# A change to a kernel

A Trainium2 kernel in Tile for eight cores. Each change is traced through the code before it is run; then its result is given, and at the end why.

## The inputs

From the reference program:

~~~python
D_MODEL = 1024
BATCH = 1
SEQ = 256
DEPTH = 1
HEAD_DIM = 64
NSA_KV_GROUPS = 2
NSA_HEADS = (D_MODEL // 2) // HEAD_DIM
NSA_HPG = NSA_HEADS // NSA_KV_GROUPS
NSA_WIDTH = NSA_HEADS * HEAD_DIM
NSA_BRANCHES = 3
CMP_BLOCK = 32
CMP_STRIDE = 16
CMP_HIDDEN = 256
SEL_BLOCK = 64
SEL_TOPN = 16
WINDOW = 512
DIFF_QK_DIM = 64
DIFF_V_DIM = 2 * DIFF_QK_DIM
DIFF_HEADS = (D_MODEL - NSA_WIDTH) // DIFF_V_DIM
DIFF_WIDTH = DIFF_HEADS * DIFF_V_DIM
MIX_WIDTH = NSA_WIDTH + DIFF_WIDTH
N_ATTN_HEADS = NSA_HEADS + DIFF_HEADS
OFF_NSA_KV = NSA_WIDTH
OFF_NSA_GATE = OFF_NSA_KV + NSA_BRANCHES * 2 * NSA_KV_GROUPS * HEAD_DIM
OFF_DIFF_Q = OFF_NSA_GATE + NSA_HEADS * NSA_BRANCHES
OFF_DIFF_K = OFF_DIFF_Q + DIFF_HEADS * 2 * DIFF_QK_DIM
OFF_DIFF_V = OFF_DIFF_K + DIFF_HEADS * 2 * DIFF_QK_DIM
IN_COLS = OFF_DIFF_V + DIFF_WIDTH
REL_BUCKETS = 32
REL_MAX_DIST = 128
PEER_HEADS = 8
PEER_NKEYS = 128
PEER_EXPERTS = PEER_NKEYS ** 2
PEER_TOPK = 16
PEER_QDIM = 256
QBLOCK = 128
def setup_float32(seed: int = 0) -> dict:
    key = jax.random.key(0)
    ks = jax.random.split(key, 22)
    f32 = jnp.float32
    L, D = DEPTH, D_MODEL
    def nrm(k, shape, sd):
        return sd * jax.random.normal(k, shape, f32)
    return {
        'x': nrm(ks[0], (BATCH, SEQ, D), 1.0),
        'c': nrm(ks[1], (BATCH, D), 1.0),
        'rel_bias': nrm(ks[2], (REL_BUCKETS, N_ATTN_HEADS), 0.5),
        'ada_w': nrm(ks[3], (L, D, 6 * D), 0.5 * D ** -0.5),
        'ada_b': nrm(ks[4], (L, 6 * D), 0.02),
        'norm1_g': 1.0 + nrm(ks[5], (L, D), 0.02),
        'norm2_g': 1.0 + nrm(ks[6], (L, D), 0.02),
        'w_in': nrm(ks[7], (L, D, IN_COLS), D ** -0.5),
        'w_out': nrm(ks[8], (L, MIX_WIDTH, D), MIX_WIDTH ** -0.5),
        'cmp_pos': nrm(ks[9], (L, 2, CMP_BLOCK, HEAD_DIM), 0.02),
        'cmp_w1': nrm(ks[10], (L, 2, CMP_BLOCK * HEAD_DIM, CMP_HIDDEN), (CMP_BLOCK * HEAD_DIM) ** -0.5),
        'cmp_w2': nrm(ks[11], (L, 2, CMP_HIDDEN, HEAD_DIM), CMP_HIDDEN ** -0.5),
        'lam_q1': nrm(ks[12], (L, DIFF_QK_DIM), 0.1),
        'lam_k1': nrm(ks[13], (L, DIFF_QK_DIM), 0.1),
        'lam_q2': nrm(ks[14], (L, DIFF_QK_DIM), 0.1),
        'lam_k2': nrm(ks[15], (L, DIFF_QK_DIM), 0.1),
        'diff_subln_g': 1.0 + nrm(ks[16], (L, DIFF_V_DIM), 0.02),
        'peer_wq': nrm(ks[17], (L, D, PEER_HEADS * PEER_QDIM), D ** -0.5),
        'peer_sub_keys': nrm(ks[18], (L, 2, PEER_NKEYS, PEER_QDIM // 2), (PEER_QDIM // 2) ** -0.5),
        'peer_u': nrm(ks[19], (L, PEER_EXPERTS, D), D ** -0.5),
        'peer_v': nrm(ks[20], (L, PEER_EXPERTS, D), 1.0),
        'final_g': 1.0 + nrm(ks[21], (D,), 0.02),
    }
def setup_float32(seed=0):
    import zlib
    import numpy as np
    out = dict(_drawn_inputs(seed))
    spreads = {}
    factors = {'norm1_g': 4.566,
     'cmp_pos': 22.009,
     'lam_q1': 2.972,
     'lam_q2': 21.916,
     'diff_subln_g': 19.554,
     'final_g': 7.544,
     'norm2_g': 3.745}
    for name, (base, spread) in spreads.items():
        noise = np.random.default_rng([zlib.crc32(name.encode()), seed]).standard_normal(out[name].shape)
        drawn = base * np.exp(spread * noise) if base else spread * noise
        out[name] = __import__('jax').numpy.asarray(drawn.astype(out[name].dtype))
    for name, factor in factors.items():
        out[name] = (out[name] * factor).astype(out[name].dtype)
    return out
def setup_inputs():
    return {k: jnp.asarray(v).astype(jnp.bfloat16) for k, v in setup_float32(0).items()}
~~~

## The kernel

This version passes the check below. Parts that the changes do not touch are left out, as marked.

~~~python
import math
import ml_dtypes
import numpy as np
import concourse.bass as bass
from concourse import mybir
A = mybir.AluOpType
F = mybir.ActivationFunctionType
X = mybir.AxisListType.X
BF = mybir.dt.bfloat16
F32 = mybir.dt.float32
I32 = mybir.dt.int32
CORES = ("core_a", "core_b", "hbm")
NEG = -1e30
def input_shard_spec():
    return {
        "c": (None, CORES),
        "ada_w": (None, CORES, None),
        "peer_u": (None, CORES, None),
        "peer_v": (None, CORES, None),
    }
def _consts():
    c = np.zeros((128, 128 * 4 + 2 + 512), np.float32)
# ... lines 23 to 35 left out
def _codes():
    t = [(a << 4) | b for a in range(2) for b in range(16)]
    t += [(a << 4) | b for a in (2, 3) for b in range(5)]
    t += [(a << 4) | b for a in range(4, 16) for b in range(3)]
    row = np.concatenate([np.arange(128), np.arange(128), np.array(t)]).astype(np.int32)
    return np.broadcast_to(row, (128, row.size)).copy()
LAM_INIT = 0.8 - 0.6 * math.exp(-0.3 * 0)
def kernel(tc, ins, outs):
    with tc.manual_schedule():
        _body(tc, ins, outs[0])
def _body(tc, ins, out):
    nc = tc.nc
    V, S, G, T, SY = nc.vector, nc.scalar, nc.gpsimd, nc.tensor, nc.sync
    mm = T.matmul
    cst = nc.inline_tensor(_consts(), name="cst")
    cstu = nc.inline_tensor(_codes(), name="cstu")
    gate = nc.dram_tensor("gate", [16, 1], F32)
    gateb = nc.dram_tensor("gateb", [16, 1], BF)
    dd = nc.dram_tensor("dtoep", [12, 512], BF)
    with tc.sbuf_pool(name="sb", bufs=1) as sb, tc.psum_pool(name="pa", bufs=4) as pa, tc.psum_pool(
        name="pb", bufs=2
    ) as pb, tc.psum_pool(name="pt", bufs=2) as ptp, tc.sbuf_pool(name="unp", bufs=2) as unp:
        def st(shape, dt, name, tag=None):
            return sb.tile(shape, dt, name=name, tag=tag or name)
        def PA(shape=(128, 512), dt=F32):
            return pa.tile(list(shape), dt, name="pa")
        def PB(shape=(128, 512), dt=F32):
            return pb.tile(list(shape), dt, name="pb")
        def PT(shape=(128, 1024), dt=BF):
            return ptp.tile(list(shape), dt, name="pt")
        cs = st([128, 514 + 512], BF, "cs")
        ccol = st([128, 1], BF, "ccol")
        xn = st([128, 2, 1024], BF, "xn", "xn")
# ... lines 69 to 71 left out
        S.dma_start(out=cs[:, 0:514], in_=cst[:, 0:514])
        SY.dma_start(out=ccol[:], in_=ins["c"].rearrange("o p -> p o"))
        xv = ins["x"].rearrange("o (j p) d -> p (o j) d", p=128)
        SY.dma_start(out=xn[:, 0], in_=xv[:, 0])
        SY.dma_start(out=ada1[:], in_=ins["ada_w"][0, :, 0:2048])
        SY.dma_start(out=xn[:, 1], in_=xv[:, 1])
        S.preload_act_table_set("natural_log_exp_and_others")
        S.dma_start(out=relx[0:32, :], in_=ins["rel_bias"][:, :])
        S.dma_start(out=cs[:, 514:1026], in_=cst[:, 514:1026])
        pid = SY.partition_id()
        pidG = G.partition_id()
        pidS = S.partition_id()
        ident, anti, iota, ones, vld, Eoh = (
            cs[:, 0:128], cs[:, 128:256], cs[:, 256:384], cs[:, 384:512], cs[:, 512:513], cs[:, 514:1026],
        )
# ... lines 87 to 92 left out
        W = ins["w_in"].rearrange("o (k p) n -> p (o k) n", p=128)
        wa = st([128, 8, 963], BF, "wa", "wa")
# ... lines 95 to 97 left out
        def load_w(dst, n, src):
            SY.dma_start(out=wa[:, :, dst : dst + n], in_=W[:, :, bass.ds(src, n)])
        w1 = st([128, 16, 64], BF, "w1")
        posr = st([16, 128], BF, "posr")
        ada2 = st([128, 4096], BF, "ada2")
        w2 = st([64, 2, 4, 64], BF, "w2")
        xo = st([32, 1024], BF, "xo")
        woN = st([128, 4, 1024], BF, "woN")
        woD = st([128, 4, 1024], BF, "woD")
        wq = st([128, 8, 256], BF, "wq")
        skr = st([128, 2, 128], BF, "skr")
        codes = st([128, 256 + 78], I32, "codes")
        vv = st([128, 16, 1024], BF, "vv")
        U = ins["peer_u"].rearrange("o (n p) d -> p (o n) d", p=128)
        Vd = ins["peer_v"].rearrange("o (n p) d -> p (o n) d", p=128)
        ngate = iter(range(16))
        def hold(ap):
            i = next(ngate)
            SY.dma_start(out=(gate if ap.dtype == F32 else gateb)[i : i + 1, :], in_=ap)
        mod1 = st([128, 8, 16], F32, "mod1")
        mod2 = st([128, 8, 32], F32, "mod2")
        hidA = st([64, 8, 30], BF, "hidA")
        rN = st([128, 8, 32], BF, "rN")
        rD = st([128, 8, 16], BF, "rD")
        H = st([128, 8, 8, 32], BF, "H")
        RT = [st([128, 3, 16], BF, f"RT{j}") for j in range(2)]
        GR = [st([128, 8, 256], BF, f"GR{j}") for j in range(2)]
        rR = [st([128, 8, 128], BF, f"rR{j}") for j in range(2)]
        fin = [st([128, 8, 128], BF, f"fin{j}") for j in range(2)]
        allb = [mod1, mod2, hidA, rN, rD, H, *RT, *GR, *rR, *fin]
        with tc.collective(replica_groups=[list(range(8))], shared_outs=[b[:] for b in allb], sems=len(allb)) as cc:
            sem = iter(cc.sems)
            def xchg(dst, src, **kw):
                s = next(sem)
                n = cc.remote_dma_broadcast_einops(dst, src, remote_sem=s, **kw)
                cc.wait_inc(s, n, acquire=[dst])
# ... lines 134 to 141 left out
            V.reciprocal(ce[:], ce[:])
            sil = st([128, 2], BF, "sil")
            V.tensor_mul(cf[:], ce[:], cf[:])
            V.tensor_copy(sil[:, 0:1], cf[:])
            V.tensor_sub(sil[:, 1:2], cf[:], sil[:, 0:1])
            ss = st([128, 2], F32, "ss")
            junk = st([128, 128], BF, "junk")
            hT = st([128, 8, 256], BF, "hT")
            rstd1 = st([128, 2], F32, "rstd1")
            XP = [PA() for _ in range(4)]
            def rsqrt(dst, src, tmp, scale):
                S.activation(tmp, src, F.Ln, scale=scale, bias=epst[:, 0:1])
                S.activation(dst, tmp, F.Exp, scale=-0.5)
            def xp(k):
                return XP[k // 2][:, (k % 2) * 256 : (k % 2) * 256 + 256]
            def x_half(j):
                S.activation(hT[:, 4 * j : 4 * j + 4].rearrange("p a b -> p (a b)"), xn[:, j], F.Square, accum_out=ss[:, j : j + 1])
                rsqrt(rstd1[:, j : j + 1], ss[:, j : j + 1], ss[:, j : j + 1], 1.0 / 1024)
                dhi = st([128, 128], BF, f"dhi{j}")
                dlo = st([128, 128], BF, f"dlo{j}")
                V.tensor_scalar_mul(dhi[:], ident, rstd1[:, j : j + 1])
                V.scalar_tensor_tensor(out=dlo[:], in0=ident, scalar=rstd1[:, j : j + 1], in1=dhi[:], op0=A.mult, op1=A.subtract)
                return dhi, dlo
            def x_mm(j, d, ks=range(8)):
                for k in ks:
                    for i in range(2):
                        mm(xp(k)[:, j * 128 : (j + 1) * 128], lhsT=xn[:, j, k * 128 : (k + 1) * 128], rhs=d[i][:], start=(i == 0), stop=(i == 1))
            wt = ptp.tile([128, 512], F32, name="pt")
            def warm(n):
                for _ in range(n):
                    mm(wt[:], lhsT=ident, rhs=cs[:, 0:512], start=True, stop=True)
            warm(5)
            d0 = x_half(0)
            x_mm(0, d0, range(4))
            pm = PB()
            for n in range(16):
                mm(pm[:, 2 * n : 2 * n + 2], lhsT=ada1[:, n * 128 : (n + 1) * 128], rhs=sil[:], start=True, stop=True)
            pd = PB()
            mm(pd[0:12, :], lhsT=relx[:], rhs=Eoh[0:33, :], start=True, stop=True)
            dsb = st([12, 512], BF, "dsb")
            m1s = st([128, 16], F32, "m1s")
            V.reduce_sum(m1s[:], pm[:, 0:32].rearrange("p (j h) -> p j h", h=2), axis=X)
            xchg(mod1[:], m1s[:], repeat="R p f -> S p R f")
            x_mm(0, d0, range(4, 8))
            d1 = x_half(1)
            V.tensor_copy(dsb[:], pd[0:12, :])
            G.dma_start(out=dd[:, :], in_=dsb[:])
            bN = st([128, 256], BF, "bN")
            base = dd[bass.ds(pidG, 1), 0:16]
            G.dma_start(out=bN[:], in_=bass.AP(dd, base.offset, [[1, 128], [1, 256]]))
            bD = st([128, 256], BF, "bD")
            base = dd[bass.ds(pidG // 2 + 8, 1), bass.ds((1 - pidG % 2) * 16, 16)]
            G.dma_start(out=bD[:], in_=bass.AP(dd, base.offset, [[32, 8], [1, 16], [1, 256]]))
            lamq = st([128, 4, 64], BF, "lamq")
            for i, n in enumerate(("lam_q1", "lam_k1", "lam_q2", "lam_k2")):
                G.dma_start(out=lamq[:, i, :], in_=ins[n][0, :].partition_broadcast(128))
            pv = PT()
            T.transpose(pv[:, 0:73], vrow[0:73, :], ident[0:73, 0:73])
            vt = st([128, 73], F32, "vt")
            V.tensor_copy(vt[:], pv[:, 0:73])
# ... lines 202 to 206 left out
            x_mm(1, d1)
            warm(4)
            load_w(0, 128, 512 + par * 128)
            hold(m1s[0:1, 0:1])
            SY.dma_start(out=posr[:], in_=ins["cmp_pos"].rearrange("o v (a b) d -> (o v) a (b d)", b=2)[bass.ds(par, 1)].rearrange("v a f -> (v a) f"))
            load_w(128, 64, 768 + g64)
            load_w(192, 64, 1024 + g64)
            SY.dma_start(
                out=w1[:],
                in_=ins["cmp_w1"].rearrange("o v (a p) h -> p (o v) a h", p=128)[:, bass.ds(par, 1), :, bass.ds((pid // 2) * 64, 64)].rearrange("p v a h -> p (v a) h"),
            )
            load_w(256, 64, pid * 64)
            load_w(579, 128, 1816 + d128)
            load_w(707, 128, 1304 + d128)
            load_w(576, 3, 1280 + pid * 3)
            load_w(320, 64, 896 + g64)
            load_w(384, 64, 1152 + g64)
# ... lines 224 to 240 left out
            def xf_(*ks):
                for k in ks:
                    S.activation(xf[:, k], xp(k), F.Identity, scale=a1[:, k : k + 1], bias=shA[:, k : k + 1])
                    if k % 2 == 0:
                        G.tensor_tensor(out=hL[:, k], in0=xf[:, k], in1=hT[:, k], op=A.subtract)
            def proj(c0, n=128, pool=PA, more=False):
                p = pool()
                for k in range(8):
                    mm(p[0:n, 0:256], lhsT=wa[:, k, c0 : c0 + n], rhs=hT[:, k], start=(k == 0), stop=(k == 7 and not more))
                return p
            def proj_lo(p, c0):
                for k in (0, 2, 4, 6, 1, 3, 5, 7):
                    mm(p[:, 0:256], lhsT=wa[:, k, c0 : c0 + 128], rhs=hL[:, k], start=False, stop=(k == 7))
            tok = st([128, 2, 256], BF, "tok")
            p = proj(0, pool=PB)
            S.copy(tok[0:64, 0, :], p[0:64, 0:256])
            V.tensor_copy(tok[64:128, 0, 0:255], p[0:64, 1:256])
            S.copy(tok[0:64, 1, :], p[64:128, 0:256])
            V.tensor_copy(tok[64:128, 1, 0:255], p[64:128, 1:256])
            p = proj(128, pool=PB)
            kT = st([128, 256], BF, "kT")
            S.copy(kT[:], p[:, 0:256])
            xf_(0, 1, 2, 3, 4, 5, 6, 7)
            pp_ = PT()
            T.transpose(pp_[:, 0:16], posr[:], ident[0:16, 0:16])
            posT = st([128, 16], BF, "posT")
            V.tensor_copy(posT[:], pp_[:, 0:16])
            ph = PB()
            for a in range(16):
                mm(ph[0:64, 0:30], lhsT=w1[:, a], rhs=tok[:, :, 2 * a : 2 * a + 225 : 16], start=(a == 0), stop=(a == 15))
            for a in range(16):
                mm(ph[0:64, 32:33], lhsT=w1[:, a], rhs=posT[:, a : a + 1], start=(a == 0), stop=(a == 15))
            p = proj(256, 64, pool=PB)
            qT = st([128, 256], BF, "qT")
            for k in (1, 3):
# ... lines 276 to 282 left out
            V.tensor_scalar(out=hu[:], in0=hu[:], scalar1=0.044715, scalar2=1.0, op0=A.mult, op1=A.add)
            V.tensor_mul(hu[:], hu[:], hx[:])
            V.tensor_scalar_max(hu[:], hu[:], -50.0)
            S.activation(hu[:], hu[:], F.Exp, scale=-2.0 * math.sqrt(2.0 / math.pi))
            V.tensor_scalar_add(hu[:], hu[:], 1.0)
            V.reciprocal(hu[:], hu[:])
            hid = st([64, 30], BF, "hid")
            V.tensor_mul(hid[:], hu[:], hx[:])
            xchg(hidA[:], hid[:], repeat="R p f -> S p R f")
            S.mul(qT[0:64, :], p[0:64, 0:256], 0.125)
            S.mul(qT[64:128, :], p[0:64, 0:256], 0.125)
            pdk = proj(579, 128, PB, True)
            hold(hu[0:1, 0:1])
            un0 = st([128, 2, 1024], BF, "un0", "xn")
            SY.dma_start(out=un0[:], in_=U[:, 0:2])
            SY.dma_start(out=ada2[:], in_=ins["ada_w"][0, :, 2048:6144])
            SY.dma_start(out=xo[:], in_=ins["x"][0, bass.ds(pid * 32, 32), :])
            SY.dma_start(out=woN[:], in_=ins["w_out"][0, 0:512].rearrange("(h p) n -> p h n", p=128))
            SY.dma_start(out=woD[:], in_=ins["w_out"][0, 512:1024].rearrange("(h p) n -> p h n", p=128))
            def maxes(segs, name):
                nm = st([128, len(segs)], F32, name + "m")
                for i, (ap, w) in enumerate(segs):
                    V.tensor_reduce(out=nm[:, i : i + 1], in_=ap, axis=X, op=A.max, negate=True)
                return nm
            def exps(segs, nm, name):
                sm = st([128, len(segs)], F32, name + "s")
                P = []
                for i, (ap, w) in enumerate(segs):
                    pt = st([128, w], BF, f"{name}p{i}")
                    S.activation(pt[:], ap, F.Exp, bias=nm[:, i : i + 1], accum_out=sm[:, i : i + 1])
                    P.append(pt)
                V.reciprocal(sm[:], sm[:])
                return P, sm
            def diag(scal, name):
                d = st([128, 128], BF, name)
                V.tensor_scalar_mul(d[:], ident, scal)
                return d
            def nsa_logits(j):
                w = 128 * (j + 1)
                L = [PA(), PA()]
                for b in range(2):
                    mm(L[b][:, 0:w], lhsT=anti, rhs=bN[:, 128 - 128 * j : 256], start=True, stop=False)
                    mm(L[b][:, 0:w], lhsT=qT[b * 64 : (b + 1) * 64, j * 128 : (j + 1) * 128], rhs=kT[b * 64 : (b + 1) * 64, 0:w], start=False, stop=True)
                return [(L[b][:, 0:w], w) for b in range(2)]
            def nsa_coef(j, sm):
                c = st([128, 2], F32, f"cf{j}")
                V.tensor_mul(c[:], sm[:], gt[:, j, 1:3])
                return [diag(c[:, i : i + 1], f"dn{j}{i}") for i in range(2)]
            def nsa_pt(j, P, dgn):
                pp = PA()
                for b in range(2):
                    for s in range(j + 1):
                        c = b * (j + 1) + s
                        mm(pp[:, c * 128 : (c + 1) * 128], lhsT=P[b][:, s * 128 : (s + 1) * 128], rhs=dgn[b][:], start=True, stop=True)
                pT_ = st([128, 256 * (j + 1)], BF, f"pT{j}")
                S.copy(pT_[:], pp[:, 0 : 256 * (j + 1)])
                return pT_
            def nsa_o(j, pT_):
                for b in range(2):
                    for s in range(j + 1):
                        c = b * (j + 1) + s
                        mm(pN[:, j * 128 : (j + 1) * 128], lhsT=vn[:, s, b * 128 : (b + 1) * 128], rhs=pT_[:, c * 128 : (c + 1) * 128], start=(c == 0), stop=False)
            uT = st([128, 16, 8, 128], BF, "uT")
            un1 = unp.tile([128, 2, 1024], BF, name="un")
            un = [un0[:], un1[:]]
            def u_t(e):
                pu = PT()
                for k in range(8):
                    T.transpose(pu[:, k * 128 : (k + 1) * 128], un[e // 2][:, e % 2, k * 128 : (k + 1) * 128], ident)
                return pu
            def u_e(e, pu, eng):
                dst = uT[:, e].rearrange("p k t -> p (k t)")
                if eng is V:
                    V.tensor_copy(dst, pu[:])
                else:
                    S.copy(dst, pu[:])
            def u_pair(i, ev=None):
                p0, p1 = u_t(2 * i), u_t(2 * i + 1)
                u_e(2 * i, p0, ev or V)
                u_e(2 * i + 1, p1, S)
# ... lines 363 to 387 left out
            kc = st([64, 15], BF, "kc")
            S.copy(kc[:], pk[0:64, bass.ds((pidS // 4) * 15, 15)])
            vc = st([15, 128], BF, "vc")
            for u in range(2):
                S.copy(vc[:, u * 64 : (u + 1) * 64], pk[0:15, bass.ds((pidS // 4) * 64 + 64, 64)])
            lp = st([128, 2, 64], F32, "lp")
            V.tensor_mul(lp[:], lamq[:, 0::2, :], lamq[:, 1::2, :])
            ls = st([128, 2], F32, "ls")
            V.reduce_sum(ls[:], lp[:], axis=X)
            S.activation(ls[:], ls[:], F.Exp)
            nlam = st([128, 1], F32, "nlam")
            V.tensor_sub(nlam[:], ls[:, 1:2], ls[:, 0:1])
            V.tensor_scalar_add(nlam[:], nlam[:], -LAM_INIT)
            LD = [PA(), PA()]
            for m in range(2):
                mm(LD[m][:, 0:256], lhsT=anti, rhs=bD[:], start=True, stop=False)
            for m in range(2):
                mm(LD[m][:, 0:256], lhsT=dqT[m * 64 : (m + 1) * 64].rearrange("p s i -> p (s i)"), rhs=dkT[m * 64 : (m + 1) * 64, :], start=False, stop=True)
            sd = [(LD[m][:, 0:256], 256) for m in range(2)]
            md_ = maxes(sd, "dif")
# ... lines 408 to 410 left out
            for j in range(2):
                p = PA()
                for k in range(8):
                    mm(p[:, 0:259], lhsT=hT[:, k, j * 128 : (j + 1) * 128], rhs=wa[:, k, 320:579], start=(k == 0), stop=(k == 7))
                pvs.append(p)
            PD, smd = exps(sd, md_, "dif")
            V.tensor_mul(smd[:, 1:2], smd[:, 1:2], nlam[:])
            dg = [diag(smd[:, m : m + 1], f"dg{m}") for m in range(2)]
            Lc = PA()
            for j in range(2):
                nb = 7 + 8 * j
                mm(Lc[:, j * 16 : j * 16 + nb], lhsT=anti, rhs=bN[:, 159 - 128 * j : 256 : 16], start=True, stop=False)
                mm(Lc[:, j * 16 : j * 16 + nb], lhsT=qT[0:64, j * 128 : (j + 1) * 128], rhs=kc[:, 0:nb], start=False, stop=True)
            pq = PA()
            for s in range(2):
                for m in range(2):
                    mm(pq[:, s * 128 : (s + 1) * 128], lhsT=PD[m][:, s * 128 : (s + 1) * 128], rhs=dg[m][:], start=(m == 0), stop=(m == 1))
            for j in range(2):
                p = pvs[j]
                V.tensor_scalar_max(gt[:, j], p[:, 256:259], -80.0)
                S.copy(vn[:, j, 256:384], p[:, 128:256])
            S.activation(gt[:], gt[:], F.Exp, scale=-1.0)
            sc = [(Lc[:, j * 16 : j * 16 + 7 + 8 * j], 7 + 8 * j) for j in range(2)]
            pdT = st([128, 256], BF, "pdT")
            V.tensor_copy(pdT[:], pq[:, 0:256])
            mc = maxes(sc, "cm")
            V.tensor_scalar_add(gt[:], gt[:], 1.0)
            V.reciprocal(gt[:], gt[:])
            V.tensor_mul(gt[:, 0, 0:1], gt[:, 0, 0:1], vld)
            pN = PB()
            dg1 = nsa_coef(1, sm1)
            Pc, smc = exps(sc, mc, "cm")
            po = PA()
            for s in range(2):
                mm(po[:, 0:128], lhsT=pdT[:, s * 128 : (s + 1) * 128], rhs=vn[:, s, 256:384], start=(s == 0), stop=(s == 1))
            so = st([128, 1], F32, "so")
            S.activation(junk[:], po[:, 0:128], F.Square, accum_out=so[:])
            rsqrt(so[:], so[:], so[:], 1.0 / 128)
            od = st([128, 128], BF, "od")
            V.tensor_copy(od[:], po[:, 0:128])
            dg0 = nsa_coef(0, sm0)
            dgo = diag(so[:, 0:1], "dgo")
            for j in (0, 1):
                p = pvs[j]
                V.tensor_copy(
                    vn[:, j, 0:256].rearrange("p (b u d) -> p b u d", b=2, u=2),
                    p[:, 0:128].rearrange("p (b d) -> p b d", b=2).unsqueeze(2).to_broadcast([128, 2, 2, 64]),
                )
            pT1 = nsa_pt(1, P1, dg1)
            pz = PA()
            mm(pz[:, 0:128], lhsT=od[:], rhs=dgo[:], start=True, stop=True)
            sD = st([128, 8, 16], BF, "sD")
            V.tensor_scalar_mul(sD[:], pz[:, 0:128].rearrange("p (s i) -> p s i", s=8), subg[:, 0:1])
            xchg(rD[:], sD[:], rearrange="R p S t -> S p R t")
            pT0 = nsa_pt(0, P0, dg0)
            V.tensor_mul(smc[:], smc[:], gt[:, :, 0])
            dgc = [diag(smc[:, j : j + 1], f"dgc{j}") for j in range(2)]
            nsa_o(1, pT1)
            pc_ = PB()
            for j in range(2):
                nb = 7 + 8 * j
                mm(pc_[0:nb, j * 128 : (j + 1) * 128], lhsT=Pc[j][:, 0:nb], rhs=dgc[j][:], start=True, stop=True)
            pTc = st([15, 256], BF, "pTc")
            V.tensor_copy(pTc[0:7, 0:128], pc_[0:7, 0:128])
            V.tensor_copy(pTc[:, 128:256], pc_[0:15, 128:256])
            mm(pN[:, 128:256], lhsT=vc[:, :], rhs=pTc[:, 128:256], start=False, stop=True)
            nsa_o(0, pT0)
            mm(pN[:, 0:128], lhsT=vc[0:7, :], rhs=pTc[0:7, 0:128], start=False, stop=True)
            sN = st([128, 8, 32], BF, "sN")
            S.copy(sN[:].rearrange("p s t -> p (s t)"), pN[:, 0:256])
            xchg(rN[:], sN[:], rearrange="R p S t -> S p R t")
            pm2 = PB()
            for n in range(32):
                mm(pm2[:, 2 * n : 2 * n + 2], lhsT=ada2[:, n * 128 : (n + 1) * 128], rhs=sil[:], start=True, stop=True)
            m2s = st([128, 32], F32, "m2s")
            V.reduce_sum(m2s[:], pm2[:, 0:64].rearrange("p (j h) -> p j h", h=2), axis=X)
            xchg(mod2[:], m2s[:], repeat="R p f -> S p R f")
            pxo = PT()
            for k in range(8):
                T.transpose(pxo[:, k * 32 : (k + 1) * 32], xo[:, k * 128 : (k + 1) * 128], ident[0:32, 0:32])
            xoT = st([128, 8, 32], F32, "xoT")
            V.tensor_copy(xoT[:].rearrange("p k t -> p (k t)"), pxo[:, 0:256])
            u_pair(0)
            def bk(ap, n=32):
                return ap.unsqueeze(2).to_broadcast([128, 8, n])
            def bt(ap, n=32):
                return ap.unsqueeze(1).to_broadcast([128, 8, n])
            unw = st([128, 4, 2, 1024], BF, "unw", "wa")
            un += [unw[:, i] for i in range(4)]
            for i in range(1, 4):
                SY.dma_start(out=un[i], in_=U[:, 2 * i : 2 * i + 2])
            hold(rN[0:1, 0, 0:1])
            SY.dma_start(out=wq[:], in_=ins["peer_wq"].rearrange("o (k p) n -> p (o k) n", p=128)[:, :, bass.ds(pid * 256, 256)])
            SY.dma_start(out=skr[:], in_=ins["peer_sub_keys"].rearrange("o v k d -> k (o v) d"))
            SY.dma_start(out=codes[:], in_=cstu[:, :])
            for i in range(4, 6):
                SY.dma_start(out=un[i], in_=U[:, 2 * i : 2 * i + 2])
            iotaR = st([128, 128, 16], BF, "iotaR", "hT")
            G.tensor_copy(iotaR[:], iota.unsqueeze(2).to_broadcast([128, 128, 16]))
            psk = PT()
            skT = st([128, 2, 128], BF, "skT")
            for p_ in range(2):
                T.transpose(psk[:, p_ * 128 : (p_ + 1) * 128], skr[:, p_], ident)
            V.tensor_copy(skT[:].rearrange("p a b -> p (a b)"), psk[:, 0:256])
            un6 = unp.tile([128, 2, 1024], BF, name="un")
            un7 = st([128, 2, 1024], BF, "un7", "xn")
            un += [un6[:], un7[:]]
            for i in range(6, 8):
                SY.dma_start(out=un[i], in_=U[:, 2 * i : 2 * i + 2])
            rN2 = st([128, 4, 32], BF, "rN2")
            V.tensor_copy(rN2[0:64], rN[0:64, 0::2, :])
            V.tensor_copy(rN2[64:128], rN[64:128, 1::2, :])
            md = st([128, 32], F32, "md")
            V.reduce_sum(md[:], mod2[:].rearrange("p r f -> p f r"), axis=X)
            V.tensor_add(md[:], md[:], bT[:, 16:48])
            gA, shF, gF = md[:, 0:8], md[:, 8:16], md[:, 24:32]
            a2 = st([128, 8], F32, "a2")
            V.tensor_scalar_add(a2[:], md[:, 16:24], 1.0)
            V.tensor_mul(a2[:], a2[:], vt[:, 56:64])
            pw = PB()
            for c in range(8):
                d = pw[:, c * 32 : (c + 1) * 32]
                for h in range(4):
                    mm(d, lhsT=woN[:, h, c * 128 : (c + 1) * 128], rhs=rN2[:, h], start=(h == 0), stop=False)
                for h in range(4):
                    mm(d, lhsT=woD[:, h, c * 128 : (c + 1) * 128], rhs=rD[:, 2 * h : 2 * h + 2].rearrange("p a b -> p (a b)"), start=False, stop=(h == 3))
            u_e(2, u_t(2), S)
            x1 = st([128, 8, 32], F32, "x1")
            V.tensor_mul(x1[:], pw[:, 0:256].rearrange("p (k t) -> p k t", k=8), bk(gA))
            V.tensor_add(x1[:], x1[:], xoT[:])
            def colnorm(xx, name, n):
                sq = st([128, 8, n], BF, name + "q")
                V.tensor_mul(sq[:], xx, xx)
                pn = PB()
                for k in range(8):
                    mm(pn[:, 0:n], lhsT=ones, rhs=sq[:, k], start=(k == 0), stop=(k == 7))
                r = st([128, n], F32, name + "r")
                rsqrt(r[:], pn[:, 0:n], r[:], 1.0 / 1024)
                return r
            r2 = colnorm(x1[:], "n2", 32)
            h2 = st([128, 8, 32], F32, "h2")
            V.tensor_mul(h2[:], x1[:], bk(a2[:]))
            pu3 = u_t(3)
            V.tensor_mul(h2[:], h2[:], bt(r2[:]))
            hs = st([128, 8, 32], BF, "hs")
            V.tensor_add(hs[:], h2[:], bk(shF))
            xchg(H[:], hs[:], repeat="R p k t -> S p R k t")
            u_e(3, pu3, V)
            u_pair(2)
            u_pair(3)
            hold(H[0:1, 7, 7, 31:32])
            for i in range(4):
                SY.dma_start(out=vv[:, 2 * i : 2 * i + 2], in_=Vd[:, 2 * i : 2 * i + 2])
            qp = st([128, 2, 2, 8, 16], BF, "qp")
            for p_ in range(2):
                pq_ = PB()
                for k in range(8):
                    mm(pq_[:, 0:256], lhsT=wq[:, k, p_ * 128 : (p_ + 1) * 128], rhs=H[:, :, k, :], start=(k == 0), stop=(k == 7))
                V.tensor_copy(qp[:, p_].rearrange("p j r i -> p r j i"), pq_[:, 0:256].rearrange("p (r j i) -> p r j i", r=8, j=2))
            act = st([128, 16, 256], BF, "act", "ada2")
            def umm(e2):
                p = PA()
                for i in range(2):
                    for k in range(8):
                        mm(p[:, i * 256 : (i + 1) * 256], lhsT=uT[:, 2 * e2 + i, k], rhs=H[:, :, k, :], start=(k == 0), stop=(k == 7))
                return p
            def gelu(e2, p):
                S.activation(act[:, 2 * e2 : 2 * e2 + 2].rearrange("p a t -> p (a t)"), p[:], F.Gelu_apprx_tanh)
            def uphase(e2):
                gelu(e2, umm(e2))
            iota16 = iota[:, 0:16]
            psb = []
            for j in range(2):
                p = PB()
                for p_ in range(2):
                    mm(p[:, p_ * 128 : (p_ + 1) * 128], lhsT=qp[:, p_, j].rearrange("p r i -> p (r i)"), rhs=skT[:, p_], start=True, stop=True)
                psb.append(p)
            zs = []
            rts_ = []
            def topk(j):
                v16 = st([128, 2, 16], F32, f"v16{j}")
                w_ = st([128, 2, 128], F32, f"w_{j}", ("ada1", "w1")[j])
                w2_ = st([128, 2, 128], F32, f"w2_{j}", ("w2", "xo")[j])
                yield
                V.scalar_tensor_tensor(out=w_[:].rearrange("p a b -> p (a b)").bitcast(I32), in0=psb[j][:, 0:256].bitcast(I32), scalar=-128, in1=codes[:, 0:256], op0=A.bitwise_and, op1=A.bitwise_or)
                for p_ in range(2):
                    yield
                    V.max(out=v16[:, p_, 0:8], in_=w_[:, p_])
                for p_ in range(2):
                    yield
                    V.match_replace(out=w2_[:, p_], in_to_replace=v16[:, p_, 0:8], in_values=w_[:, p_], imm_value=-3e38)
                for p_ in range(2):
                    yield
                    V.max(out=v16[:, p_, 8:16], in_=w2_[:, p_])
                cand = st([128, 78], F32, f"cand{j}")
                for o, a0, na, nb in ((0, 0, 2, 16), (32, 2, 2, 5), (42, 4, 12, 3)):
# ... lines 607 to 613 left out
                yield
                V.scalar_tensor_tensor(out=cand[:].bitcast(I32), in0=cand[:].bitcast(I32), scalar=-256, in1=codes[:, 256:334], op0=A.bitwise_and, op1=A.bitwise_or)
                cw = st([128, 78], F32, f"cw{j}")
                best = st([128, 16], F32, f"best{j}")
# ... lines 618 to 639 left out
                rt = st([128, 3, 16], BF, f"rt{j}")
                zs.append(z)
                oh = st([128, 2, 16, 16], BF, f"oh{j}")
                yield
# ... lines 644 to 647 left out
                with nc.allow_low_precision("small exact integers"):
                    V.reduce_sum(rt[:, 0:2], oh[:], axis=X)
                yield
                V.reciprocal(z[:], z[:])
                yield
                V.tensor_scalar_mul(rt[:, 2], be[:], z[:, 0:1])
                rts_.append(rt)
            def run(*gens):
                live = list(gens)
                while live:
                    for g in list(live):
                        try:
                            next(g)
                        except StopIteration:
                            live.remove(g)
            def steps(g, n):
                for _ in range(n):
                    next(g)
            def send_rt(j, rt):
                prt = PT()
                for q in range(3):
                    T.transpose(prt[0:16, q * 128 : (q + 1) * 128], rt[:, q], ident)
                rts = st([16, 3, 8, 16], BF, f"rts{j}")
                V.tensor_copy(rts[:].rearrange("k q s i -> k (q s i)"), prt[0:16, 0:384])
                xchg(RT[j][:], rts[:], rearrange="R k q S i -> S (R k) q i")
            late = st([128, 2, 2, 2048], BF, "late", "wa")
            wv = late[:, 0].rearrange("p j (e r i) -> p j e r i", e=16, r=8)
            o1 = late[:, 1, 0].rearrange("p (c t) -> p c t", t=16)
            o2 = late[:, 1, 1].rearrange("p (c t) -> p c t", t=16)
            GS = [st([128, 8, 16, 16], BF, f"GS{j}", ("woN", "hL")[j]) for j in range(2)]
            def onehots(j):
                def b(q):
                    return RT[j][:, q, :].unsqueeze(1).to_broadcast([128, 128, 16])
                V.tensor_tensor(out=o2, in0=iotaR[:], in1=b(1), op=A.is_equal)
                V.tensor_tensor(out=o1, in0=iotaR[:], in1=b(0), op=A.is_equal)
                V.tensor_tensor(out=o1, in0=o1, in1=b(2), op=A.mult)
            def gates_mm(j, g0=0, g1=4):
                for i4 in range(g0, g1):
                    pg = PB()
                    for i in range(4):
                        t = i4 * 4 + i
                        mm(pg[:, i * 128 : (i + 1) * 128], lhsT=o2[:, :, t], rhs=o1[:, :, t], start=True, stop=True)
                    S.copy(GS[j][:].rearrange("p s e t -> p t (s e)")[:, i4 * 4 : i4 * 4 + 4, :], pg[:].rearrange("p (t c) -> p t c", t=4))
                if g1 == 4:
                    xchg(GR[j][:], GS[j][:].rearrange("p s e t -> p s (e t)"), rearrange="R p S f -> S p R f")
            def load_v(lo, hi, ap):
                hold(ap)
                for i in range(lo, hi):
                    SY.dma_start(out=vv[:, 2 * i : 2 * i + 2], in_=Vd[:, 2 * i : 2 * i + 2])
            t0, t1 = topk(0), topk(1)
            p0, p1 = umm(0), umm(1)
            n = 8
            steps(t0, 8)
            while not rts_:
                next(t0, None)
                next(t1, None)
                n += 1
                if n == 17:
                    u_pair(4, S)
            p2 = umm(2)
            send_rt(0, rts_[0])
            run(t1)
            p3 = umm(3)
            S.preload_act_table_set("gelu_apprx_tanh_and_others")
            gelu(0, p0)
            gelu(1, p1)
            send_rt(1, rts_[1])
            gelu(2, p2)
            gelu(3, p3)
            u_pair(5, S)
            load_v(4, 6, RT[1][0:1, 0, 0:1])
            uphase(4)
            onehots(0)
            u_pair(6, S)
            gates_mm(0, 0, 2)
            u_pair(7, S)
            gates_mm(0, 2, 4)
            uphase(5)
            load_v(6, 8, GR[0][0:1, 0, 0:1])
            onehots(1)
            uphase(6)
            gates_mm(1, 0, 2)
            uphase(7)
            gates_mm(1, 2, 4)
            acv = act[:].rearrange("p e (r j i) -> p e r j i", r=8, j=2)
            sR = [st([128, 8, 8, 16], BF, f"sR{j}", ("woN", "woD")[j]) for j in range(2)]
            def weigh(j):
                gr = GR[j][:].rearrange("p r (e i) -> p e r i", e=16)
                for e in range(0, 16, 4):
                    V.tensor_mul(wv[:, j, e : e + 4], acv[:, e : e + 4, :, j, :], gr[:, e : e + 4])
            def vphase(j, mid=()):
# ... lines 739 to 745 left out
                for h in range(2):
# ... lines 747 to 749 left out
                    )
                xchg(rR[j][:], sR[j][:].rearrange("p s d t -> p s (d t)"), rearrange="R p S f -> S p R f")
            def final(j):
                pf = PB()
                for r in range(8):
                    mm(pf[:, 0:128], lhsT=ident, rhs=rR[j][:, r], start=(r == 0), stop=(r == 7))
                y = st([128, 8, 16], F32, f"y{j}")
                V.tensor_mul(y[:], pf[:, 0:128].rearrange("p (k t) -> p k t", k=8), bk(gF, 16))
# ... lines 758 to 763 left out
                yield
                py = PT()
                T.transpose(py[:, 0:128], yb[:].rearrange("p i k -> p (i k)"), ident)
                fs = st([128, 128], BF, f"fs{j}")
                V.tensor_copy(fs[:], py[:, 0:128])
                xchg(fin[j][:], fs[:], repeat="R p f -> S p R f")
                ov = out.rearrange("o (r j i) (k c) -> (o j) (i k) r c", r=8, j=2, k=8)
                for h in range(2):
                    (SY, S)[h].dma_start(out=ov[j][:, 4 * h : 4 * h + 4], in_=fin[j][:, 4 * h : 4 * h + 4])
            weigh(0)
            S.preload_act_table_set("natural_log_exp_and_others")
# ... lines 775 to 780 left out
~~~

## The check

Each version is built for the chip and then run in the instruction-level simulator with its race detector on. The run must end, and the outputs must be finite and agree with the reference within bounds. A version can fail by a data race, a semaphore race, a deadlock, NaN or inf, wrong values, a read of memory that it has not written, or a refusal by the build. The simulator fills memory that was never written with NaN and refuses most reads of bytes that still belong to an earlier tile. Tile gives a tile its slot at its first write; tiles of one tag take their slots in the order in which the code first writes them, while other ready work may be reordered; a deadlock over slots is found when the kernel is built. The race detector takes semaphore waits and drains, with what follows from them, as order. Queue order serves between TensorE's matmuls and transposes, except in the row-tile case below; on another engine it does not order a compute instruction's write after an earlier compute instruction's read, whatever the distance. It also counts as data races, when nothing orders them, two engines on one PSUM bank and 32-partition quadrant, reads included; two matmuls from different row tiles of one tiling mode into one bank and quadrant; and two Pool instructions in which different Q7 cores both read or both write the same 16 partitions, the cores being counted from each operand's start partition. A wait on an engine's compute instruction covers its earlier compute instructions. Most reads of SBUF or PSUM bytes last written under another tensor's name are refused, padding included.

## Change 1, to the kernel above

~~~diff
--- before.py
+++ after.py
@@ -166,10 +166,10 @@
                 for k in ks:
                     for i in range(2):
                         mm(xp(k)[:, j * 128 : (j + 1) * 128], lhsT=xn[:, j, k * 128 : (k + 1) * 128], rhs=d[i][:], start=(i == 0), stop=(i == 1))
-            wt = ptp.tile([128, 512], F32, name="pt")
-            def warm(n):
+            wt = PT((128, 512), F32)
+            def warm(n, w=512):
                 for _ in range(n):
-                    mm(wt[:], lhsT=ident, rhs=cs[:, 0:512], start=True, stop=True)
+                    mm(wt[:, 0:w], lhsT=ident, rhs=cs[:, 0:w], start=True, stop=True)
             warm(5)
             d0 = x_half(0)
             x_mm(0, d0, range(4))
@@ -292,6 +292,7 @@
             S.mul(qT[0:64, :], p[0:64, 0:256], 0.125)
             S.mul(qT[64:128, :], p[0:64, 0:256], 0.125)
             pdk = proj(579, 128, PB, True)
+            SY.dma_start(out=skr[:], in_=ins["peer_sub_keys"].rearrange("o v k d -> k (o v) d"))
             hold(hu[0:1, 0:1])
             un0 = st([128, 2, 1024], BF, "un0", "xn")
             SY.dma_start(out=un0[:], in_=U[:, 0:2])
@@ -431,6 +432,7 @@
                 S.copy(vn[:, j, 256:384], p[:, 128:256])
             S.activation(gt[:], gt[:], F.Exp, scale=-1.0)
             sc = [(Lc[:, j * 16 : j * 16 + 7 + 8 * j], 7 + 8 * j) for j in range(2)]
+            warm(2, 256)
             pdT = st([128, 256], BF, "pdT")
             V.tensor_copy(pdT[:], pq[:, 0:256])
             mc = maxes(sc, "cm")
@@ -443,6 +445,9 @@
             po = PA()
             for s in range(2):
                 mm(po[:, 0:128], lhsT=pdT[:, s * 128 : (s + 1) * 128], rhs=vn[:, s, 256:384], start=(s == 0), stop=(s == 1))
+            pm2 = PB()
+            for n in range(32):
+                mm(pm2[:, 2 * n : 2 * n + 2], lhsT=ada2[:, n * 128 : (n + 1) * 128], rhs=sil[:], start=True, stop=True)
             so = st([128, 1], F32, "so")
             S.activation(junk[:], po[:, 0:128], F.Square, accum_out=so[:])
             rsqrt(so[:], so[:], so[:], 1.0 / 128)
@@ -450,6 +455,7 @@
             V.tensor_copy(od[:], po[:, 0:128])
             dg0 = nsa_coef(0, sm0)
             dgo = diag(so[:, 0:1], "dgo")
+            warm(1, 256)
             for j in (0, 1):
                 p = pvs[j]
                 V.tensor_copy(
@@ -457,12 +463,22 @@
                     p[:, 0:128].rearrange("p (b d) -> p b d", b=2).unsqueeze(2).to_broadcast([128, 2, 2, 64]),
                 )
             pT1 = nsa_pt(1, P1, dg1)
+            m2s = st([128, 32], F32, "m2s")
+            V.reduce_sum(m2s[:], pm2[:, 0:64].rearrange("p (j h) -> p j h", h=2), axis=X)
+            xchg(mod2[:], m2s[:], repeat="R p f -> S p R f")
             pz = PA()
             mm(pz[:, 0:128], lhsT=od[:], rhs=dgo[:], start=True, stop=True)
             sD = st([128, 8, 16], BF, "sD")
             V.tensor_scalar_mul(sD[:], pz[:, 0:128].rearrange("p (s i) -> p s i", s=8), subg[:, 0:1])
             xchg(rD[:], sD[:], rearrange="R p S t -> S p R t")
             pT0 = nsa_pt(0, P0, dg0)
+            psk = PT()
+            skT = st([128, 2, 128], BF, "skT")
+            for p_ in range(2):
+                T.transpose(psk[:, p_ * 128 : (p_ + 1) * 128], skr[:, p_], ident)
+            pxo = PT()
+            for k in range(8):
+                T.transpose(pxo[:, k * 32 : (k + 1) * 32], xo[:, k * 128 : (k + 1) * 128], ident[0:32, 0:32])
             V.tensor_mul(smc[:], smc[:], gt[:, :, 0])
             dgc = [diag(smc[:, j : j + 1], f"dgc{j}") for j in range(2)]
             nsa_o(1, pT1)
@@ -470,53 +486,40 @@
             for j in range(2):
                 nb = 7 + 8 * j
                 mm(pc_[0:nb, j * 128 : (j + 1) * 128], lhsT=Pc[j][:, 0:nb], rhs=dgc[j][:], start=True, stop=True)
+            warm(3, 256)
             pTc = st([15, 256], BF, "pTc")
             V.tensor_copy(pTc[0:7, 0:128], pc_[0:7, 0:128])
             V.tensor_copy(pTc[:, 128:256], pc_[0:15, 128:256])
             mm(pN[:, 128:256], lhsT=vc[:, :], rhs=pTc[:, 128:256], start=False, stop=True)
             nsa_o(0, pT0)
             mm(pN[:, 0:128], lhsT=vc[0:7, :], rhs=pTc[0:7, 0:128], start=False, stop=True)
+            warm(4)
             sN = st([128, 8, 32], BF, "sN")
             S.copy(sN[:].rearrange("p s t -> p (s t)"), pN[:, 0:256])
-            xchg(rN[:], sN[:], rearrange="R p S t -> S p R t")
-            pm2 = PB()
-            for n in range(32):
-                mm(pm2[:, 2 * n : 2 * n + 2], lhsT=ada2[:, n * 128 : (n + 1) * 128], rhs=sil[:], start=True, stop=True)
-            m2s = st([128, 32], F32, "m2s")
-            V.reduce_sum(m2s[:], pm2[:, 0:64].rearrange("p (j h) -> p j h", h=2), axis=X)
-            xchg(mod2[:], m2s[:], repeat="R p f -> S p R f")
-            pxo = PT()
-            for k in range(8):
-                T.transpose(pxo[:, k * 32 : (k + 1) * 32], xo[:, k * 128 : (k + 1) * 128], ident[0:32, 0:32])
             xoT = st([128, 8, 32], F32, "xoT")
             V.tensor_copy(xoT[:].rearrange("p k t -> p (k t)"), pxo[:, 0:256])
+            V.tensor_copy(skT[:].rearrange("p a b -> p (a b)"), psk[:, 0:256])
+            xchg(rN[:], sN[:], rearrange="R p S t -> S p R t")
             u_pair(0)
+            pu2 = u_t(2)
+            u_e(2, pu2, S)
             def bk(ap, n=32):
                 return ap.unsqueeze(2).to_broadcast([128, 8, n])
             def bt(ap, n=32):
                 return ap.unsqueeze(1).to_broadcast([128, 8, n])
             unw = st([128, 4, 2, 1024], BF, "unw", "wa")
             un += [unw[:, i] for i in range(4)]
-            for i in range(1, 4):
+            un6 = unp.tile([128, 2, 1024], BF, name="un")
+            for i in range(1, 3):
                 SY.dma_start(out=un[i], in_=U[:, 2 * i : 2 * i + 2])
-            hold(rN[0:1, 0, 0:1])
+            hold(sN[0:1, 0, 0:1])
             SY.dma_start(out=wq[:], in_=ins["peer_wq"].rearrange("o (k p) n -> p (o k) n", p=128)[:, :, bass.ds(pid * 256, 256)])
-            SY.dma_start(out=skr[:], in_=ins["peer_sub_keys"].rearrange("o v k d -> k (o v) d"))
+            un += [un6[:]]
+            for i in range(3, 7):
+                SY.dma_start(out=un[i], in_=U[:, 2 * i : 2 * i + 2])
             SY.dma_start(out=codes[:], in_=cstu[:, :])
-            for i in range(4, 6):
-                SY.dma_start(out=un[i], in_=U[:, 2 * i : 2 * i + 2])
             iotaR = st([128, 128, 16], BF, "iotaR", "hT")
             G.tensor_copy(iotaR[:], iota.unsqueeze(2).to_broadcast([128, 128, 16]))
-            psk = PT()
-            skT = st([128, 2, 128], BF, "skT")
-            for p_ in range(2):
-                T.transpose(psk[:, p_ * 128 : (p_ + 1) * 128], skr[:, p_], ident)
-            V.tensor_copy(skT[:].rearrange("p a b -> p (a b)"), psk[:, 0:256])
-            un6 = unp.tile([128, 2, 1024], BF, name="un")
-            un7 = st([128, 2, 1024], BF, "un7", "xn")
-            un += [un6[:], un7[:]]
-            for i in range(6, 8):
-                SY.dma_start(out=un[i], in_=U[:, 2 * i : 2 * i + 2])
             rN2 = st([128, 4, 32], BF, "rN2")
             V.tensor_copy(rN2[0:64], rN[0:64, 0::2, :])
             V.tensor_copy(rN2[64:128], rN[64:128, 1::2, :])
@@ -534,7 +537,6 @@
                     mm(d, lhsT=woN[:, h, c * 128 : (c + 1) * 128], rhs=rN2[:, h], start=(h == 0), stop=False)
                 for h in range(4):
                     mm(d, lhsT=woD[:, h, c * 128 : (c + 1) * 128], rhs=rD[:, 2 * h : 2 * h + 2].rearrange("p a b -> p (a b)"), start=False, stop=(h == 3))
-            u_e(2, u_t(2), S)
             x1 = st([128, 8, 32], F32, "x1")
             V.tensor_mul(x1[:], pw[:, 0:256].rearrange("p (k t) -> p k t", k=8), bk(gA))
             V.tensor_add(x1[:], x1[:], xoT[:])
@@ -557,8 +559,10 @@
             xchg(H[:], hs[:], repeat="R p k t -> S p R k t")
             u_e(3, pu3, V)
             u_pair(2)
-            u_pair(3)
-            hold(H[0:1, 7, 7, 31:32])
+            hold(hs[0:1, 0, 0:1])
+            un7 = st([128, 2, 1024], BF, "un7", "xn")
+            un += [un7[:]]
+            SY.dma_start(out=un[7], in_=U[:, 14:16])
             for i in range(4):
                 SY.dma_start(out=vv[:, 2 * i : 2 * i + 2], in_=Vd[:, 2 * i : 2 * i + 2])
             qp = st([128, 2, 2, 8, 16], BF, "qp")
@@ -663,11 +667,13 @@
             def steps(g, n):
                 for _ in range(n):
                     next(g)
+            rtss = []
             def send_rt(j, rt):
                 prt = PT()
                 for q in range(3):
                     T.transpose(prt[0:16, q * 128 : (q + 1) * 128], rt[:, q], ident)
                 rts = st([16, 3, 8, 16], BF, f"rts{j}")
+                rtss.append(rts)
                 V.tensor_copy(rts[:].rearrange("k q s i -> k (q s i)"), prt[0:16, 0:384])
                 xchg(RT[j][:], rts[:], rearrange="R k q S i -> S (R k) q i")
             late = st([128, 2, 2, 2048], BF, "late", "wa")
@@ -702,6 +708,8 @@
                 next(t0, None)
                 next(t1, None)
                 n += 1
+                if n == 12:
+                    u_pair(3, S)
                 if n == 17:
                     u_pair(4, S)
             p2 = umm(2)
@@ -715,7 +723,7 @@
             gelu(2, p2)
             gelu(3, p3)
             u_pair(5, S)
-            load_v(4, 6, RT[1][0:1, 0, 0:1])
+            load_v(4, 6, rtss[1][0:1, 0, 0, 0:1])
             uphase(4)
             onehots(0)
             u_pair(6, S)
@@ -723,7 +731,7 @@
             u_pair(7, S)
             gates_mm(0, 2, 4)
             uphase(5)
-            load_v(6, 8, GR[0][0:1, 0, 0:1])
+            load_v(6, 8, GS[0][0:1, 7, 15, 15:16])
             onehots(1)
             uphase(6)
             gates_mm(1, 0, 2)
~~~

### Trace

1. The hunks, in order.
   - `wt = PT((128, 512), F32)`: still pool `ptp`, tag "pt", bufs=2. `warm(n, w)` writes `wt[:, 0:w]`.
   - `skr` load moved up, before `hold(hu…)`.
   - `warm(2, 256)` added after `sc`.
   - `pm2 = PB()` and its 32 matmuls moved up, after `po`.
   - `warm(1, 256)` added after `dgo`.
   - `m2s` reduction and the `mod2` exchange moved before `pz`.
   - `psk` and `pxo` (both `PT()`) and their transposes moved up, after `pT0`.
   - `warm(3, 256)` after `pc_`, and `warm(4)` after the last `pN` matmul.
   - `xoT` and `skT` copies before the `rN` exchange. `u_t(2)`/`u_e(2)` directly after `u_pair(0)`.
   - `un6` taken earlier. Loads are now `range(1, 3)`, `hold(sN…)`, `wq`, `range(3, 7)`, `codes`. The old `psk` and `un7` blocks are gone.
   - The old `u_e(2, u_t(2), S)` is removed.
   - `hold(hs…)`, then `un7` with its load. `u_pair(3)` moves to `n == 12`.
   - `rtss` list. The two `load_v` holds now read `rtss[1]` and `GS[0]`.

2. Operands of the new warm matmuls. `lhsT=ident` is [128,128] bf16, `rhs=cs[:, 0:w]` is written by the first `cst` DMA (columns 0:514), and the output is 256 or 512 fp32, 1 or 2 KiB in one bank. That respects the Trainium skill's PSUM page: one matmul output fits in one bank. Legal.

3. Banks and the "pb" tag. Pools take 4 + 2 + 2 = 8 banks, unchanged. First-write order in "pb" is now `pm2`, then `pN` (at `nsa_o(1, pT1)`), then `pc_`. `pm2` is read last by `V.reduce_sum(m2s…)`, which stands before `nsa_o(1)` and depends only on `pm2`. So `pc_` can take the slot that `pm2` leaves while `pN` keeps the other. `pm2` reads `ada2`, loaded on SY after `hold(hu…)`; it does not depend on anything later. Closed.

4. Exchange order. `mod2` now takes its semaphore before `rD` and `rN`. `sem = iter(cc.sems)` hands them out in trace order and every core runs the same trace. `allb` has 6 + 4×2 = 14 entries, and the exchanges still number 14. No count changes.

5. Tag "pt", two slots. Which tiles are alive while `wt` is? `wt` is first written by `warm(5)`. Previously its last write was the `warm(4)` after `x_mm(1, d1)`. A tile is released only after all of its accessors, and now the accessors run on through `warm(2, 256)`, `warm(1, 256)`, `warm(3, 256)` to the last `warm(4)` after the final `pN` matmul. So one of the two slots stays with `wt` all that way. `pv` and `pp_` take the other slot in turn; each is copied out before the next, so one slot is enough for them. Lines 363 to 387 are left out; whether they use "pt" is not judged.

6. The same tag at the moved transposes. The code writes, in this order on TensorE:
   - `T.transpose(psk[:, …], skr[:, p_], ident)`: `psk` takes the remaining slot. Held now: `wt`, `psk`.
   - `T.transpose(pxo[:, …], xo…)`: a third tile of the tag. It needs `wt` or `psk` to be released.
   - Release of `wt` needs `warm(3, 256)` and `warm(4)`, both later on the same TensorE stream.
   - Release of `psk` needs `V.tensor_copy(skT…, psk[:, 0:256])`, later on VectorE.

   Can the VectorE copy go first? In the text it stands after `V.tensor_copy(xoT…, pxo[:, 0:256])`, which reads `pxo` and so waits for the blocked transposes. It also stands after `V.tensor_copy(pTc…, pc_…)`, whose matmuls stand behind the `pxo` transposes on TensorE. `_body` runs under `tc.manual_schedule()`, which reads as keeping the written order on each engine. Then `pxo` waits for `skT`, `skT` waits behind `xoT`, and `xoT` waits for `pxo`; the `wt` route waits for TensorE instructions behind the blocked one. A closed cycle over slots. If the copy of `psk` were allowed to move ahead of its engine's text, this particular cycle would open, since the copy itself needs only `psk`.

7. The moved `u_t(2)`. With e = 2 it reads `un[e // 2]` = `un[1]`, the tile `un1`, partition block 0. Who writes `un1` first? The only printed writer is `SY.dma_start(out=un[i], in_=U[:, 2 * i : 2 * i + 2])` with i = 1 in `for i in range(1, 3)`, and that loop stands after `pu2 = u_t(2)` and `u_e(2, pu2, S)`. In the earlier text `u_t(2)` came after the `pw` matmuls, behind the load. Now the read precedes the first write, and the DMA becomes a write after that read. `un1` has no slot until its first write, so the transposes refer to bytes nobody has filled. Whatever the schedule of step 6, this cannot give the right `uT[:, 2]`. Lines 363 to 387 could hold an earlier load, but the printed loop starts at i = 1, which would then be a second load of the same rows.

8. Remaining list of `un`. After `un += 4 × unw` the indices 2 to 5 are `unw`, then `un6` is index 6, appended before `range(3, 7)`; `un7` is index 7. `un6` is the second tile of `unp` (bufs=2), so it needs no release of `un1`. `un7` shares "xn" with `un0`, whose readers `u_t(0)` and `u_t(1)` are earlier. Fine.

9. Moved holds. `hold(sN[0:1, 0, 0:1])`, `hold(hs[0:1, 0, 0:1])`, `rtss[1][0:1, 0, 0, 0:1]` and `GS[0][0:1, 7, 15, 15:16]` are single bf16 elements to `gateb`, each from an SBUF tile written earlier in the text. `hold(hs…)` releases the `vv` loads earlier, but `vv` is a fresh tile. The number of holds stays below 16. No fault there.

10. `u_pair(3, S)` at `n == 12`: `uT` 6 and 7 are needed first by `umm(3)`, after the loop; `u_pair(4, S)` still follows at 17. `skr` is loaded well before its transposes. `xo` likewise. Both close.

11. Weighing. Two faults remain: the slot cycle on "pt" at `pxo`, and `u_t(2)` reading `un1` before its load. The slot cycle lies earlier in the text and would be met when the build places slots, before any simulated read. The `un1` read comes before the first write of `un1` and, if it gets to run, would be an unwritten read. The forecast is a deadlock over slots, with a read of unwritten memory as the alternative; a pass is very unlikely.

Verdict before the run: it deadlocks (chance of passing: 3 in 100).

### Result

The version deadlocked.

~~~text
concourse.bass_interp.DeadlockException: Deadlock detected!
Tile pt_685 (needed by I-686, InstMatmult from kernel.py::481) is waiting for a slot of tag 'pt' (without tag= or offset=, a tile's tag is its name) of pool 'pt' (bufs=2); all of that tag's slots are held by pt_187, pt_681.
If the tiles on a line above must be live at the same time, raise bufs= for their tag or give some of them another tag.
Core 0, ins I-687, InstMatmult from kernel.py::481 deadlocked waiting for instruction I-686, InstMatmult from kernel.py::481 to start in instruction I-687
Core 0, ins I-688, InstMatmult from kernel.py::481 deadlocked waiting for instruction I-687, InstMatmult from kernel.py::481 to start in instruction I-688
Core 0, ins I-690, InstMatmult from kernel.py::481 deadlocked waiting for instruction I-688, InstMatmult from kernels/tile_own_9
~~~

## Trying a fix

Step 6 found this: pt_187 is `wt`, pt_681 is `psk`, and pt_685 is `pxo`, whose transpose I-686 at line 481 waits for their slots; the cut remainder lists followers. Step 7 found the second fault, `u_t(2)` before the load of `un1`, mended too.

~~~diff
--- before.py
+++ after.py
@@ -477,4 +477,5 @@
             for p_ in range(2):
                 T.transpose(psk[:, p_ * 128 : (p_ + 1) * 128], skr[:, p_], ident)
+            V.tensor_copy(skT[:].rearrange("p a b -> p (a b)"), psk[:, 0:256])
             pxo = PT()
             for k in range(8):
@@ -499,9 +500,6 @@
             xoT = st([128, 8, 32], F32, "xoT")
             V.tensor_copy(xoT[:].rearrange("p k t -> p (k t)"), pxo[:, 0:256])
-            V.tensor_copy(skT[:].rearrange("p a b -> p (a b)"), psk[:, 0:256])
             xchg(rN[:], sN[:], rearrange="R p S t -> S p R t")
             u_pair(0)
-            pu2 = u_t(2)
-            u_e(2, pu2, S)
             def bk(ap, n=32):
                 return ap.unsqueeze(2).to_broadcast([128, 8, n])
@@ -513,4 +511,6 @@
             for i in range(1, 3):
                 SY.dma_start(out=un[i], in_=U[:, 2 * i : 2 * i + 2])
+            pu2 = u_t(2)
+            u_e(2, pu2, S)
             hold(sN[0:1, 0, 0:1])
             SY.dma_start(out=wq[:], in_=ins["peer_wq"].rearrange("o (k p) n -> p (o k) n", p=128)[:, :, bass.ds(pid * 256, 256)])
~~~

The `skT` copy now frees the slot of `psk` before `pxo` needs it, and depends only on earlier TensorE work; `wt` may keep the other slot until the last `warm(4)`. `u_t(2)` now follows the load of `un[1]`. No tile, exchange or byte is added. The remaining risk is a fault that the deadlock hid, perhaps in the moved `pm2` or the early holds, so a pass is likely but not certain. Chance of passing: 85 in 100.

The patched version passed the check.

The pass confirms that freeing `psk` before `pxo` opens the slot cycle, though the patched version was not run on a chip. The patch removes the slot cycle and the order that step 7 faulted. The `pxo` transposes, and the attention matmuls behind them, now wait for the `skT` copy. Another place to mend, which was not run, is to leave the `skT` copy where change 1 put it and to write the `pxo` transposes and the `xoT` copy after it, since by then `warm(4)` also stands in front. No run tested the `u_t(2)` move alone.

## Why change 1 failed

A tile gives its slot back only after its last access, and where each engine keeps the written order, as under `tc.manual_schedule()`, a third tile of a two-slot tag can start only if one holder's last access does not stand behind it. The message gives the first half: all slots of the tag are held. The step 6 cycle gives the second.

In the first passing kernel the last printed use of `wt` was the early `warm(4)` after `x_mm(1, d1)`, long before `psk` and `pxo`. There `u_t(2)` also stood behind the load of `un1`. In straight code like this, Tile makes a read wait for a write of the same tile only if the code places that write before it.

The build stops while the instructions are being ordered, so no program exists and nothing reaches a chip.

The trace in hindsight. The forecast of the trace was right. Step 6 decided it. Its in-order reading of `tc.manual_schedule()` was a guess that the result fits, and the patched version passes with the copy of `psk` moved ahead, as its last sentence expected. Step 7 has one false detail: "partition block 0"; `un[1][:, 0]` is index 0 of the second, free dimension, on all 128 partitions. The counts of step 4 hold: 14 buffers and 14 exchanges. Of the holds that step 9 bounds, six are printed.

Step 7's second fault, `u_t(2)` before the load of `un1`, was not run, since the build stopped first, and it is a fault only if the left-out lines hold no earlier load of `un1`. The patched version lacks it: `u_t(2)` stands after the loop that loads `un[1]`. Steps 5 and 7 left lines 363 to 387 open; the message names only two holders.

To carry over. When a change adds later uses of a tile, or moves tiles of its tag, recount the slots of the tag at every tile written in between. Where all slots are held, check that at least one holder's last access does not stand behind the waiting write, either on one engine or through a chain of waits over several.
